# A change to a kernel

A Trainium2 kernel in raw Bass. Each change is traced through the code before it is run; then its result is given, and at the end why.

## The inputs

From the reference program:

~~~python
D_MODEL = 1024
BATCH = 1
SEQ = 512
DEPTH = 2
CHUNK = 64
N_MIXERS = 2
N_MLSTM = (DEPTH + 1) // 2
N_DIFF = DEPTH // 2
M_HEADS = 4
M_DK = D_MODEL // M_HEADS
M_DV = D_MODEL // M_HEADS
M_CONV = 4
M_IN_COLS = 2 * M_HEADS * M_DK + 2 * M_HEADS * M_DV + 2 * M_HEADS
D_HEADS = 8
D_HD = D_MODEL // (2 * D_HEADS)
D_VD = 2 * D_HD
D_IN_COLS = 3 * D_HEADS * D_VD
Q_BLOCK = 128
REL_BUCKETS = 32
REL_MAX_DIST = 128
D_FF = 2816
FFN_CONV = 3
LN_EPS = 1e-5
DEEPNORM_ALPHA = (2.0 * DEPTH) ** 0.25
DEEPNORM_BETA = (8.0 * DEPTH) ** -0.25
CTX_LEN = 256
GRID_W = 64
HEAD_DIM = 64
N_HEADS = D_MODEL // HEAD_DIM
CONV_CH = D_MODEL // 2
FOURIER_CH = D_MODEL // 2
FOURIER_GROUP = 64
CONV_WIDTH = 3
WIN_ROWS = 8
WIN_COLS = 16
D_FF_2 = 4 * D_MODEL
N_MOD = 6
EPS = 1e-6
_drawn_inputs = setup_inputs
def setup_inputs(seed=0):
    out = dict(first_inputs(seed))
    for name, value in second_inputs(seed + 1).items():
        if name != "x":
            out[name + "_2"] = value
    return out
def setup_inputs(seed=0):
    import zlib
    import numpy as np
    out = dict(_drawn_inputs(seed))
    spreads = {}
    factors = {'m_conv_b': 8.0,
     'm_norm_g': 8.0,
     'd_norm_g': 8.0,
     'f_conv_b': 5.436,
     'ctx_2': 24.464,
     'norm_mix_g_2': 5.683,
     'norm_mlp_g_2': 37.688,
     'na_q_g_2': 200.0,
     'na_k_g_2': 200.0,
     'na_rpb_2': 200.0,
     'c_ctx_2': 8.0,
     'na_w_qkv_2': 8.0,
     'na_w_out_2': 8.0}
    for name, (base, spread) in spreads.items():
        noise = np.random.default_rng([zlib.crc32(name.encode()), seed]).standard_normal(out[name].shape)
        drawn = base * np.exp(spread * noise) if base else spread * noise
        out[name] = __import__('jax').numpy.asarray(drawn.astype(out[name].dtype))
    for name, factor in factors.items():
        out[name] = (out[name] * factor).astype(out[name].dtype)
    return out
~~~

## The kernel

This version passes the check below. Parts that the changes do not touch are left out, as marked.

~~~python
from contextlib import ExitStack
import numpy as np
import concourse.bass as bass
from concourse import mybir
F32 = mybir.dt.float32
F32R = mybir.dt.float32r
ALU = mybir.AluOpType
ACT = mybir.ActivationFunctionType
AX = mybir.AxisListType.X
ds = bass.ds
P = 128
D = 1024
KT = D // P
T = 512
C = 256
TC = T + C
FF = 2816
FT = FF // P
MLP_GROUPS = 4
ALPHA = 4.0 ** 0.25
LAMBDA_INIT = 0.8 - 0.6 * float(np.exp(-0.3))
MH, DK = 4, 256
DH, DHD = 8, 64
NH, NHD = 16, 64
GRID = 64
ROWS = T // GRID
WIN = 16
MASKED = -1e30
NA_KEY0 = (0, 64, 192, 256)
NA_STRIP0 = (128, 64, 64, 0)
NA_MASK = (0, 1, 1, 2)
NA_VTILES = (0, 64, 128, 192, 256, 320, 384)
def plan():
    phases, j0, kinds, adas = [], 0, {}, [16]
    def add(kind, n, layer, src, fill, nk=KT, ctx=False, ada=None, **more):
        nonlocal j0
        phases.append(dict(kind=kind, n=n, layer=layer, src=src, fill=fill, nk=nk, ctx=ctx, ada=ada,
                           j0=j0, seen=kinds.get(kind, 0), **more))
        j0 += n
        kinds[kind] = kinds.get(kind, 0) + n
        if ada is not None:
            assert ada == adas[-1]
            adas.append(ada + n)
# ... lines 44 to 47 left out
    def ffn(layer, u_fill, h_fill, ada):
        for g in range(3):
            tiles = min(KT, FT - g * KT)
            up_ada, down_ada = ada[2 * g:2 * g + 2]
            add("up", 2 * tiles, layer, "u", u_fill, ada=up_ada, group=g)
            add("down", KT, layer, "h", h_fill, nk=tiles, ada=down_ada, group=g, last=g == 2, gate=5)
            h_fill += tiles
        return h_fill
# ... lines 56 to 59 left out
    h = ffn(1, 24, h, (140, 156, 164, None, 180, None))
    add("ab", 16, 2, "u", 32, ctx=True)
    add("res2", 8, 2, "o", 16, ctx=True, gate=2)
    def mlp(layer, u_fill, h_fill, ctx):
        for g in range(MLP_GROUPS):
            add("mlp_up", KT, layer, "u", u_fill, ctx=ctx, group=g)
            add("down", KT, layer, "h", h_fill, ctx=ctx, group=g, last=g == 3, gate=5)
            h_fill += KT
        return h_fill
    h = mlp(2, 40, h, True)
    add("na_q", 8, 3, "u", 48)
    add("na_k", 8, 3, "u", 48, ctx=True)
    add("na_v", 8, 3, "u", 48, ctx=True)
    add("res2", 8, 3, "o", 24, gate=2)
    mlp(3, 56, h, False)
    assert adas[-1] == NADA
    return phases, j0
NADA = 4 * 48
PHASES, NJ = plan()
def columns():
    at, n = {}, 0
    for name, width in (("bada", 2 * NADA), ("ln_g", 4 * KT), ("ln_b", 4 * KT),
                        ("mconv_w", 16 * 4), ("mconv_b", 16), ("mnorm_g", KT), ("dnorm_g", KT),
                        ("fconv_w", 2 * 3 * 2 * FT), ("fconv_b", 2 * 2 * FT), ("rms_g", 4 * KT),
                        ("abconv_w", 3 * 4), ("qg", 1), ("kg", 1), ("gate_b", 1), ("eps5", 1), ("eps6", 1)):
        at[name] = (n, n + width)
        n += width
    return at, n
COL, NPRM = columns()
def ada_width(a):
    return 2 if 96 <= a < 164 else 1
def flat(ap):
    return ap.rearrange("p a n -> p (a n)")
class Steps:
    def __init__(self, engine, semaphore):
        self.engine, self.semaphore, self.count, self.offset = engine, semaphore, 0, 0
    def link(self, instruction):
        instruction.then_inc(self.semaphore, 1)
        self.count += 1
        self.engine.wait_ge(self.semaphore, self.offset + self.count)
    def enter(self, i, per):
        self.start, self.per, self.offset = self.count, per, i * per
    def leave(self, rounds):
        assert self.count - self.start == self.per, (self.count - self.start, self.per)
        self.count, self.offset = self.start + rounds * self.per, 0
def at_least(engine, semaphore, value):
    if not (isinstance(value, int) and value <= 0):
        engine.wait_ge(semaphore, value)
def is_first(i):
    return isinstance(i, int) and i == 0
# ... lines 110 to 125 left out
def build(nc, a, out):
    with ExitStack() as stack:
        sem_made = {}
        def S(name):
            if name not in sem_made:
                sem_made[name] = stack.enter_context(nc.semaphore(name))
            return sem_made[name]
        KB = 1024
        base = (nc.sbuf_base + 511) // 512 * 512
        A_X = base
        A_CT = A_X + 16 * KB
        A_B = A_CT + 8 * KB
        A_Y = A_B + 48 * KB
        A_U = A_Y + 24 * KB
        A_W = A_U + 48 * KB
        A_RAW = A_W + 32 * KB
        A_ADA = A_RAW + 8 * KB
        A_T = A_ADA + 8 * KB
        A_C = A_T + 6 * KB
        def at(name, shape, offset, dtype=F32):
            return nc.alloc_sbuf_tensor_at(name, [P] + shape, dtype, offset=offset)
        XT = at("XT", [KT, T], A_X)
        CT = at("CT", [KT, C], A_CT)
        Hh = at("Hh", [KT, TC], A_B, F32R)
        Hl = at("Hl", [KT, TC], A_B + 24 * KB, F32R)
        TG = at("TG", [2, T], A_Y + 16 * KB)
# ... lines 152 to 154 left out
        ZS = at("ZS", [TC], A_U)
        WH = at("WH", [4, KT, P], A_W, F32R)
        WL = at("WL", [4, KT, P], A_W + 16 * KB, F32R)
        RAW = at("RAW", [2, KT, P], A_RAW)
        ADA = at("ADA", [2, D], A_ADA)
        ADA0 = at("ADA0", [8, D], A_B + 16 * KB)
        CB = at("CB", [2, D], A_CT)
        TT = at("TT", [2, TC], A_T)
        RS = at("RS", [TC], A_T)
        UF = at("UF", [KT, TC], A_Y)
        SQ = at("SQ", [KT, T], A_B)
        OH = at("OH", [KT, T], A_B, F32R)
        OL = at("OL", [KT, T], A_B + 16 * KB, F32R)
        o = A_C
        IDENT = at("IDENT", [P], o); o += 512
        MEAN = at("MEAN", [P], o); o += 512
        HALF = at("HALF", [P], o); o += 512
        TRI = at("TRI", [P], o); o += 512
        PRM = at("PRM", [NPRM], o); o += (4 * NPRM + 31) // 32 * 32
        MOD = at("MOD", [NADA, 2], o); o += 8 * NADA
        AD = at("AD", [4, 2], o); o += 32
        G2 = at("G2", [KT, 2], o); o += 64
        B2 = at("B2", [KT, 2], o); o += 64
        GATE = at("GATE", [KT, 2], o); o += 64
        COLS = at("COLS", [32], o); o += 128
        FLOOR = at("FLOOR", [16], o); o += 64
        SS = at("SS", [32], o); o += 128
        RSC = at("RSC", [32], o); o += 128
        SM = at("SM", [64], o); o += 256
        assert o <= nc.sbuf_usable_end, (o, nc.sbuf_usable_end)
        QK = at("QK", [16, T], A_B)
        VX = at("VX", [4, MH, DK + 2], A_B + 32 * KB)
        OS = at("OS", [KT, T], A_B + 49 * KB)
        GW = at("GW", [KT, P], A_B)
        GWh = at("GWh", [KT, P], A_B + 4 * KB, F32R)
        GWl = at("GWl", [KT, P], A_B + 8 * KB, F32R)
        GR = at("GR", [8, T], A_B + 32 * KB)
        GM = at("GM", [3, T], A_B + 65 * KB)
        SEL = nc.alloc_sbuf_tensor_at("SEL", [4, 4, P], F32, offset=A_U + 40 * KB)
        HN = at("HN", [4, D], A_U)
        WT = at("WT", [4, T], A_U + 16 * KB)
        PT = at("PT", [2, 4, T], A_U + 24 * KB)
        QD = at("QD", [16, T], A_B)
        VD = at("VD", [4, D], A_B + 32 * KB)
        STRIP = at("STRIP", [2, T], A_Y)
        DLAM = at("DLAM", [4 * DHD], A_Y + 4 * KB)
        DTMP = at("DTMP", [4 * DHD], A_Y + 5 * KB)
        ZD = at("ZD", [3, 2, T], A_U + 32 * KB)
        PD = at("PD", [2, T], A_U + 24 * KB)
        PTD = at("PTD", [2, T], A_U + 28 * KB)
        AXT = at("AXT", [TC], A_T)
        PRODW = T + C + 3
        APR = at("APR", [PRODW], A_Y + 12 * KB)
        ACV = at("ACV", [PRODW], A_Y + 16 * KB)
        FTT = at("FTT", [4, TC], A_Y)
        OH2 = at("OH2", [KT, TC], A_B, F32R)
        OL2 = at("OL2", [KT, TC], A_B + 24 * KB, F32R)
        FG = at("FG", [6, 4, 2 * P], A_U)
        DCS = at("DCS", [2 * P], A_ADA)
        DX = at("DX", [2, 4, T], A_U + 25 * KB)
        DC = at("DC", [2, 2, C], A_U + 41 * KB)
        QN = at("QN", [KT, T], A_CT)
        VN = at("VN", [9, D], A_B + 8 * KB)
        KN = at("KN", [KT, TC], A_B + 44 * KB)
        ON = at("ON", [4, D], A_U)
        ZN = at("ZN", [3, T], A_U + 40 * KB)
        PN = at("PN", [2, T], A_U + 20 * KB)
        PTN = at("PTN", [2, T], A_U + 24 * KB)
# ... lines 223 to 226 left out
        NST = at("NST", [2, 384], A_U + 28 * KB)
        NBM = at("NBM", [2, 3, 256], A_U + 31 * KB)
        NMK = at("NMK", [3, 256], A_U + 37 * KB)
        NSQ = at("NSQ", [TC], A_B + 68 * KB)
        NRS = at("NRS", [2, TC], A_ADA)
        BANK = [stack.enter_context(nc.psum_tensor(f"bank{b}", [P, T], F32)) for b in range(2)]
        JUNK = stack.enter_context(nc.psum_tensor("junk", [P, 2 * T], F32))
        BANK += [JUNK[:, 0:T], JUNK[:, T:2 * T]]
        BANK += [stack.enter_context(nc.psum_tensor(f"bank{b}", [P, T], F32)) for b in range(4, 8)]
        def banks_of(p):
            return (0, 1, 4, 7) if p["layer"] < 2 else (0, 1)
        def bank_of(p, u):
            b = banks_of(p)
            return BANK[b[u % len(b)]]
        def prm(name, i=0, n=1):
            c = COL[name][0]
            return PRM[:, ds(c + i, n)]
        block = stack.enter_context(nc.Block())
        phases, njobs = PHASES, NJ
        E_READY = {"u": "u_ready", "h": "h_ready", "o": "o_ready"}
        def gate_of(tile, w=0):
            return GATE[:, ds(tile, 1), w:w + 1].rearrange("p a b -> p (a b)")
        def peeled(p):
            return p["j0"] == 0 or (p["seen"] == 0 and p["kind"] in ("v", "up", "na_k", "na_v", "res"))
        def first(p, kind, layer):
            return p["kind"] == kind and p["layer"] == layer and not (p.get("group") or 0)
        NA_J_END = next((p["j0"] for p in PHASES if first(p, "res2", 3)))
# ... lines 254 to 270 left out
        def norm_after(p):
            if p["kind"] == "res" or (p["kind"] == "down" and p["last"] and p["layer"] < 2):
                return "ln", 2 * p["layer"] + (p["kind"] == "down"), False
            if p["kind"] == "res2":
                return "rms", 2 * (p["layer"] - 2) + 1, p["layer"] == 2
            if p["kind"] == "down" and p["last"] and p["layer"] == 2:
                return "rms", 2, True
            return None
        D_J_END = next(p["j0"] for p in PHASES if first(p, "res", 1))
        F_J_END = next(p["j0"] for p in PHASES if first(p, "res2", 2))
        @block.sync
        def _(sp):
            sp.dma_start(CB[:, 0], a["cb"][0]).then_inc(S("cb_land"), 16)
            def load_raw(j, s):
                at_least(sp, S("lo_done"), j - 1)
                sp.dma_start(RAW[:, s], a["wst"][ds(j, 1)].rearrange("a p k n -> (a p) k n"))\
                    .then_inc(S(f"raw_land{s}"), 16)
            def load_ada(j, s):
                at_least(sp, S("ada_done"), j - 1)
                sp.dma_start(ADA[:, s], a["ast"][ds(j, 1)].rearrange("a p n -> (a p) n")).then_inc(S(f"ada_land{s}"), 16)
            for j in range(16):
                at_least(sp, S("ada_done"), j - 7)
                sp.dma_start(ADA0[:, j % 8], a["ast"][j]).then_inc(S(f"ada_begin{j % 8}"), 16)
                if j == 1:
                    sp.dma_start(PRM[:], a["prm"]).then_inc(S("prm_land"), 16)
                if j == 3:
                    sp.dma_start(GW[:], a["gw"]).then_inc(S("gw_land"), 16)
                if j == 7:
                    sp.dma_start(XT[:], a["xt"]).then_inc(S("x_land"), 16)
                if j in (10, 12):
                    load_raw(j // 2 - 5, j // 2 - 5)
            for dst, name in ((IDENT, "ident"), (MEAN, "mean"), (HALF, "half"), (TRI, "tri")):
                sp.dma_start(dst[:], a[name]).then_inc(S("const_land"), 16)
            pending = None
            for n, p in enumerate(phases):
                def body(i, p=p, ada_before=None):
                    for u in range(4):
                        if not (p["j0"] == 0 and is_first(i) and u < 2):
                            load_raw(i * 4 + (p["j0"] + u), u % 2)
                        if ada_before is not None:
                            load_ada(ada_before + u, u % 2)
                        elif not is_first(i) and p["ada"] is not None:
                            load_ada(i * 4 + (p["ada"] - 4 + u), u % 2)
# ... lines 314 to 324 left out
        def norm_pool(pool, p):
            idx = 2 * p["layer"] + (p["kind"] == "down")
            for t in range(KT):
                if idx == 3:
                    pool.wait_ge(S("x_sq0"), t + 1)
                else:
                    pool.wait_ge(S("uf_done"), 8 * UFILL[idx] + t + 1)
                ins = pool.tensor_scalar(XT[:, t], XT[:, t], prm("ln_g", 8 * idx + t), prm("ln_b", 8 * idx + t),
                                         ALU.mult, ALU.add)
                ins.then_inc(S("x_done"), 1)
        UFILL = {0: 1, 1: 2, 2: 3, 3: None}
        @block.gpsimd
        def _(pool):
            def lo(j, s4, s2):
                pool.wait_ge(S("hi_done"), j + 1)
                pool.tensor_tensor(WL[:, s4], RAW[:, s2], WH[:, s4].bitcast(F32), ALU.subtract)\
                    .then_inc(S("lo_done"), 1)
# ... lines 342 to 364 left out
                def body(i, p=p):
                    for u in range(4):
                        lo(i * 4 + (p["j0"] + u), u, u % 2)
# ... lines 368 to 377 left out
        def ffn_gelu(act, j, half):
            act.wait_ge(S("bank_read"), j + 1)
            act.activation(TG[:, half], TG[:, half], ACT.Gelu).then_inc(S("gelu_done"), 1)
        def ffn_hi(act, tile, pair, half):
            act.wait_ge(S("ffn_prod"), pair + 1)
            act.activation(flat(Hh[:, ds(tile, 1), 0:T]), TA2[:, half], ACT.Copy).then_inc(S("h_hi"), 1)
        def ffn_prod(dve, pair, half):
            dve.wait_ge(S("gelu_done"), pair + 1)
            dve.tensor_tensor(TA2[:, half], TA2[:, half], TG[:, half], ALU.mult).then_inc(S("ffn_prod"), 1)
        def ffn_lo(dve, tile, pair, half):
            dve.wait_ge(S("h_hi"), pair + 1)
            dve.tensor_tensor(flat(Hl[:, ds(tile, 1), 0:T]), TA2[:, half], flat(Hh[:, ds(tile, 1), 0:T]).bitcast(F32),
                              ALU.subtract).then_inc(S("h_ready"), 1)
        def ffn_conv(p, i, u):
            c0, b0 = COL["fconv_w"][0] + 3 * 2 * FT * p["layer"], COL["fconv_b"][0] + 2 * FT * p["layer"]
            tile = 8 * p["group"] + u // 2 + FT * (u % 2)
            return lambda tap: PRM[:, ds(i * 6 + (c0 + 3 * tile + tap), 1)], PRM[:, ds(i * 2 + (b0 + tile), 1)]
        def mlstm_squares(act, h):
            for i in range(4):
                act.wait_ge(S("m_h"), 4 * h + i + 1)
                at_least(act, S("act_ss"), 4 * h + i - 1)
                act.activation(TT[:, i % 2, 0:DK], HN[:, i, h * DK:(h + 1) * DK], ACT.Square,
                               accum_out=SS[:, 4 * h + i:4 * h + i + 1]).then_inc(S("act_ss"), 1)
        def load_strip(act, h):
            act.dma_start(STRIP[:, h % 2], a["strip"][h]).then_inc(S(f"strip_land{h % 2}"), 16)
        def load_nstrip(act, h):
            act.dma_start(NST[:, h % 2], a["nstrip"][h]).then_inc(S(f"nstrip_land{h % 2}"), 16)
        def diff_exp(act, it):
            n_keys = P * (it % 4 + 1)
            act.wait_ge(S("d_max"), it + 1)
            for c in range(2):
                m, q = 8 + 4 * (it % 2) + c, 16 + 4 * (it % 2) + c
                act.activation(ZD[:, it % 3, c, 0:n_keys], ZD[:, it % 3, c, 0:n_keys], ACT.Exp, bias=SM[:, m:m + 1],
                               accum_out=SM[:, q:q + 1]).then_inc(S("d_exp"), 1)
        def diff_square(act, it):
            h, b = divmod(it, 4)
            act.wait_ge(S("d_av"), it + 1)
            at_least(act, S("d_sq"), it - 1)
            act.activation(ON[:, b, h * P:(h + 1) * P], BANK[6 + it % 2][:, 0:P], ACT.Copy)
            act.activation(TT[:, it % 2, 0:P], BANK[6 + it % 2][:, 0:P], ACT.Square,
                           accum_out=SS[:, 8 * b + h:8 * b + h + 1]).then_inc(S("d_sq"), 1)
        def head_norm_act(act, i, u, s0):
            src, w = (KN, TC) if s0 else (QN, T)
            step = i * 4 + (s0 + u)
            at_least(act, S("n_ms"), step)
            act.activation(NSQ[:, 0:w], flat(src[:, ds(i * 4 + u, 1), 0:w]), ACT.Square).then_inc(S("n_sq"), 1)
            act.wait_ge(S("n_ms"), step + 1)
            at_least(act, S("n_scaled"), step - 1)
            ins = act.activation(NRS[:, u % 2, 0:T], BANK[4][:], ACT.Sqrt, bias=prm("eps6"))
            if s0:
                ins = act.activation(NRS[:, u % 2, T:TC], BANK[7][:, 256:512], ACT.Sqrt, bias=prm("eps6"))
            ins.then_inc(S("n_root"), 1)
# ... lines 430 to 435 left out
            def split_hi(t):
                if t == 1:
                    act.wait_ge(S("n_scaled"), 2 * KT)
                if t >= 2:
                    act.wait_ge(S("n_score"), 8 * (t - 1))
                act.activation(QNh[t % 2][:], QN[:, t], ACT.Copy)
                act.activation(KNh[:, t % 2], KN[:, t], ACT.Copy).then_inc(S("n_hi"), 1)
# ... lines 443 to 445 left out
            def context_scores(it):
                act.wait_ge(S("n_score"), it + 1)
                if it >= 3:
                    act.wait_ge(S("n_exp"), it - 2)
                act.activation(ZN[:, it % 3, 256:512], BANK[2 + it % 2][:, 0:C], ACT.Copy).then_inc(S("n_zc"), 1)
            def numerators(it):
                act.wait_ge(S("n_max"), it + 1)
                if it >= 2:
                    act.wait_ge(S("n_turned"), it - 1)
                act.activation(PN[:, it % 2], ZN[:, it % 3], ACT.Exp, bias=SM[:, 8 + it % 2:9 + it % 2],
                               accum_out=SM[:, 16 + it % 2:17 + it % 2]).then_inc(S("n_exp"), 1)
# ... lines 457 to 480 left out
        def after_act(act, p, ln_act, rms_act, steps):
            what = norm_after(p)
            is_last = p is phases[-1]
            if what is None:
                return
            if what[0] == "ln":
                ln_act(p, what[1])
                if what[1] == 3 and not is_last:
                    rms_act(0, True)
            elif not is_last:
                rms_act(what[1], what[2])
        @block.scalar
        def _(act):
            steps = Steps(act, S("act_step"))
            def round_hi(j, u):
                at_least(act, S("pe_job"), j - 3)
                act.wait_ge(S(f"raw_land{u % 2}"), j // 2 * 16 + 16)
                act.activation(WH[:, u], RAW[:, u % 2], ACT.Copy).then_inc(S("hi_done"), 1)
            def round_next(i, p, u):
                c = p["j0"] + u + 3
                if isinstance(i, int):
                    j = 4 * i + c
                    if j < njobs:
                        round_hi(j, j % 4)
                    return
                act.wait_ge(S("pe_job"), i * 4 + (c - 3))
                act.wait_ge(S(f"raw_land{c % 2}"), i * 32 + (c // 2 * 16 + 16))
                act.activation(WH[:, c % 4], RAW[:, c % 2], ACT.Copy).then_inc(S("hi_done"), 1)
# ... lines 509 to 524 left out
            def ln_act(p, idx):
# ... lines 526 to 530 left out
                for t in range(KT):
                    act.wait_ge(S("centred"), 8 * k + t + 1)
                    act.activation(SQ[:, t], XT[:, t], ACT.Square).then_inc(S("squared"), 1)
                act.wait_ge(S("var_sum"), k + 1)
                act.activation(RS[:, 0:T], BANK[6][:], ACT.Sqrt, bias=prm("eps5")).then_inc(S("std_done"), 1)
# ... lines 536 to 640 left out
            for n, p in enumerate(phases):
# ... lines 642 to 720 left out
                def body(i, p=p):
                    for u in range(4):
                        round_next(i, p, u)
                        epilogue(i, p, u)
# ... lines 725 to 733 left out
                after_act(act, p, ln_act, rms_act, steps)
        def turn_out(pe, src, count, ready, done, banks, free):
            for t in range(KT):
                if t >= len(banks):
                    pe.wait_ge(S(free), t - len(banks) + 1)
                for b in range(4):
                    pe.wait_ge(S(ready), count(t, b))
                    mm = pe.transpose(BANK[banks[t % len(banks)]][:, b * P:(b + 1) * P], src[:, b, t * P:(t + 1) * P], IDENT[:])
                mm.then_inc(S(done), 1)
        def mlstm_pe(pe):
# ... lines 744 to 746 left out
            def av(h):
                for i in range(4):
                    n = 4 * h + i
                    pe.wait_ge(S("m_pt"), n + 1)
                    if n >= 2:
                        pe.wait_ge(S("m_h"), n - 1)
                    for s in range(i + 1):
                        mm = pe.matmul(BANK[4 + i % 2][:, 0:DK + 1], PT[:, h % 2, s, (i - s) * P:(i - s + 1) * P],
                                       VX[:, s, h, 0:DK + 1], start=s == 0, stop=s == i)
                    mm.then_inc(S("m_av"), 1)
            for h in range(MH):
# ... lines 758 to 761 left out
                else:
                    pe.wait_ge(S("sel_land"), 16)
                pe.matmul(BANK[6 + h % 2][:], SEL[0:4, h], GM[0:4, 0], start=True, stop=True).then_inc(S("m_mb"), 1)
                for s in range(4):
                    if h >= 1:
# ... lines 767 to 775 left out
        def diff_pe(pe):
            pe.wait_ge(S("bank_read"), D_J_END)
            pe.wait_ge(S("v_out"), 16)
            def scores(it):
                h, b = divmod(it, 4)
                for c in range(2):
                    if it >= 2:
                        pe.wait_ge(S("strip_used"), it - 1)
                    mm = pe.matmul(BANK[2 * (it % 2) + c][:, 0:P * (b + 1)], QD[64 * c:64 * c + 64, h, b * P:(b + 1) * P],
                                   QD[64 * c:64 * c + 64, 8 + h, 0:P * (b + 1)], start=True, stop=True)
                mm.then_inc(S("d_score"), 1)
            def turn(it):
                h, b = divmod(it, 4)
                pe.wait_ge(S("d_p"), it + 1)
                if it >= 2:
                    pe.wait_ge(S("d_pt"), it - 1)
                for s in range(b + 1):
                    mm = pe.transpose(BANK[4 + it % 2][:, s * P:(s + 1) * P], PD[:, it % 2, s * P:(s + 1) * P], IDENT[:])
                mm.then_inc(S("d_turned"), 1)
            def av(it):
                h, b = divmod(it, 4)
                pe.wait_ge(S("d_pt"), it + 1)
                if it >= 2:
                    pe.wait_ge(S("d_sq"), it - 1)
                for s in range(b + 1):
                    mm = pe.matmul(BANK[6 + it % 2][:, 0:P], PTD[:, it % 2, s * P:(s + 1) * P], VD[:, s, h * P:(h + 1) * P],
                                   start=s == 0, stop=s == b)
                mm.then_inc(S("d_av"), 1)
# ... lines 804 to 814 left out
        def fourier_pe(pe):
            pe.wait_ge(S("bank_read"), F_J_END)
            pe.wait_ge(S("dcs_land"), 16)
            for it in range(12):
# ... lines 819 to 821 left out
                for q in range(2):
                    mm = pe.matmul(BANK[4 + it % 4][:, q * 256:(q + 1) * 256], FTT[:, 2 * half + q, i_ * P:(i_ + 1) * P],
                                   DCS[:], start=True, stop=True)
                mm.then_inc(S("f_first"), 1)
            pe.wait_ge(S("f_g_act"), 6)
# ... lines 827 to 845 left out
                    pe.wait_ge(S("nz_done"), it - 1)
                t, q = h // 2, slice(b * P, (b + 1) * P)
                if it % 8 == 0:
                    pe.wait_ge(S("n_lo"), t + 1)
                for bank, keys in ((it % 2, slice(NA_KEY0[b], NA_KEY0[b] + 256)), (2 + it % 2, slice(T, TC))):
                    passes = ((QNh[t % 2][r, q], KNh[r, t % 2, keys]), (QNh[t % 2][r, q], KNl[r, t, keys]),
                              (QNl[r, t, q], KNh[r, t % 2, keys]))
                    for m, (w, x) in enumerate(passes):
                        mm = pe.matmul(BANK[bank][:, 0:256], w, x, start=m == 0, stop=m == 2)
                mm.then_inc(S("n_score"), 1)
            def turn(it):
                pe.wait_ge(S("n_exp"), it + 1)
                if it >= 2:
                    pe.wait_ge(S("n_pt"), it - 1)
                for s in range(4):
                    mm = pe.transpose(BANK[4 + it % 2][:, s * P:(s + 1) * P], PN[:, it % 2, s * P:(s + 1) * P], IDENT[:])
                mm.then_inc(S("n_turned"), 1)
            def av(it):
                h, b = divmod(it, 4)
                pe.wait_ge(S("n_pt"), it + 1)
                if it >= 2:
                    pe.wait_ge(S("n_o"), it - 1)
                t = h // 2
                v0 = NA_VTILES.index(NA_KEY0[b])
                v1 = NA_VTILES.index(NA_KEY0[b] + P)
                for s, tile in enumerate((v0, v1, 7, 8)):
                    mm = pe.matmul(BANK[6 + it % 2][:, 0:P], PTN[:, it % 2, s * P:(s + 1) * P], VN[:, tile, t * P:(t + 1) * P],
                                   start=s == 0, stop=s == 3)
                mm.then_inc(S("n_av"), 1)
            n = NH * 4
            scores(0)
            scores(1)
            pe.wait_ge(S("vn_out"), 3 * KT)
            for it in range(n):
                if it + 2 < n:
                    scores(it + 2)
                turn(it)
                if it >= 1:
                    av(it - 1)
            av(n - 1)
            turn_out(pe, ON, lambda t, b: 64, "n_o", "n_back", (4, 5, 6, 7), "o_lo_na")
        @block.tensor
        def _(pe):
            pe.wait_ge(S("gate_lo"), 1)
            for k in range(KT):
                pe.wait_ge(S("u_ready"), k + 1)
                for m, (w, x) in enumerate(((GWh, Uh), (GWh, Ul), (GWl, Uh))):
                    mm = pe.matmul(BANK[2][:], w[:, k], x[:, k, 0:T], start=k == 0 and m == 0, stop=k == KT - 1 and m == 2)
            mm.then_inc(S("gates_pe"), 1)
            def v_turn(i, p, u):
                kind = p["kind"]
                j = i * 4 + (p["j0"] + u)
                jj = i * 4 + (p["seen"] + u)
                pe.wait_ge(S("bank_read"), j + 1)
                if kind == "v":
                    at_least(pe, S("v_out"), jj - 1)
                    for b in range(4):
                        mm = pe.transpose(BANK[5 + u % 2][:, b * P:(b + 1) * P], TT[:, u % 2, b * P:(b + 1) * P], IDENT[:])
                else:
                    at_least(pe, S("vn_out"), 3 * jj)
                    pe.wait_ge(S("n_root"), i * 4 + (8 + u + 1))
                    starts = NA_VTILES + (T, T + P)
                    for b, s0 in enumerate(starts):
                        mm = pe.transpose(BANK[5 + b // 4][:, (b % 4) * P:(b % 4 + 1) * P], TT[:, u % 2, s0:s0 + P], IDENT[:])
                mm.then_inc(S("v_turned" + kind), 1)
            def head_norm_pe(i, p, u):
                isv = p["kind"] == "na_v"
                step = i * 4 + (8 * isv + u)
                pe.wait_ge(S("n_sq"), step + 1)
                at_least(pe, S("n_root"), step)
                mm = pe.matmul(BANK[4][:], HALF[:], NSQ[:, 0:T], start=True, stop=True)
                if isv:
                    at_least(pe, S("vn_out"), i * 12 + 3 * u)
                    mm = pe.matmul(BANK[7][:, 256:512], HALF[:], NSQ[:, T:TC], start=True, stop=True)
                mm.then_inc(S("n_ms"), 1)
            def stream(i, p):
                for u in range(4):
                    j = i * 4 + (p["j0"] + u)
                    pe.wait_ge(S("lo_done"), j + 1)
                    at_least(pe, S("bank_read"), j + 1 - len(banks_of(p)))
                    ready = S(E_READY[p["src"]])
                    xh, xl = {"u": (Uh, Ul), "h": (Hh, Hl), "o": (OH2, OL2) if p["layer"] == 2 else (OH, OL)}[p["src"]]
                    for k in range(p["nk"]):
                        if k == 5 and p["kind"] in ("na_k", "na_v") and not (u == 0 and is_first(i)):
                            head_norm_pe(i, p, u - 1)
                        pe.wait_ge(ready, p["fill"] + k + 1)
                        st, en = k == 0, k == p["nk"] - 1
                        for m, (w, x) in enumerate(((WH, xh), (WH, xl), (WL, xh))):
                            mm = pe.matmul(bank_of(p, u)[:], w[:, u, k], x[:, k, 0:T], start=st and m == 0, stop=en and m == 2)
                            if p["ctx"]:
                                mm = pe.matmul(BANK[2 + u % 2][:, 0:C], w[:, u, k], x[:, k, T:TC],
                                               start=st and m == 0, stop=en and m == 2)
                    mm.then_inc(S("pe_job"), 1)
                    if p["kind"] in ("v", "na_v") and not (u == 0 and is_first(i)):
                        v_turn(i, p, u - 1)
            def ln_pe(idx):
                pe.wait_ge(S("z_sum"), idx + 1)
                pe.matmul(BANK[5][:], MEAN[:], ZS[:, 0:T], start=True, stop=True).then_inc(S("mean_sum"), 1)
                if idx == 3:
                    for t in range(KT):
                        pe.wait_ge(S("ctx_sq"), t + 1)
                        pe.matmul(BANK[3][:, 0:C], MEAN[:], UF[:, t, T:TC], start=t == 0, stop=t == KT - 1)
                for t in range(KT):
                    pe.wait_ge(S("squared"), 8 * idx + t + 1)
                    mm = pe.matmul(BANK[6][:], MEAN[:], SQ[:, t], start=t == 0, stop=t == KT - 1)
                mm.then_inc(S("var_sum"), 1)
            def rms_pe(k, ctx):
                pe.wait_ge(S("zsq_sum"), k)
                mm = pe.matmul(BANK[5][:], MEAN[:], ZS[:, 0:T], start=True, stop=True)
                if ctx:
                    mm = pe.matmul(BANK[6][:, 0:C], MEAN[:], ZS[:, T:TC], start=True, stop=True)
                mm.then_inc(S("ms_sum"), 1)
            for n, p in enumerate(phases):
                if first(p, "v", 0):
                    pe.wait_ge(S("const_land"), 16 * 4)
                    pe.wait_ge(S("gate_rows"), 1)
                    for q in range(2):
                        for b in range(4):
                            mm = pe.transpose(BANK[2][:, 16 * q + 4 * b:16 * q + 4 * b + 4], GM[0:4, 1 + q, b * P:(b + 1) * P],
                                              IDENT[0:4, 0:4])
                    mm.then_inc(S("gate_cols_pe"), 1)
                if first(p, "res", 0):
                    mlstm_pe(pe)
                if first(p, "res", 1):
                    diff_pe(pe)
                if first(p, "res2", 2):
                    fourier_pe(pe)
                if first(p, "res2", 3):
                    neighbourhood_pe(pe)
                rounds(pe, p["n"] // 4, lambda i, p=p: stream(i, p), peel=peeled(p) or p["kind"] in ("v", "na_v", "na_k"))
                if p["kind"] in ("na_k", "na_v"):
                    head_norm_pe(p["n"] // 4 - 1, p, 3)
                if p["kind"] in ("v", "na_v"):
                    v_turn(p["n"] // 4 - 1, p, 3)
                what = norm_after(p)
                if what and what[0] == "ln":
                    ln_pe(what[1])
                    if what[1] == 3 and p is not phases[-1]:
                        for t in range(KT):
                            pe.wait_ge(S("x_sq0"), t + 1)
                            mm = pe.matmul(BANK[5][:], MEAN[:], UF[:, t, 0:T], start=t == 0, stop=t == KT - 1)
                        mm.then_inc(S("ms_sum"), 1)
                elif what and p is not phases[-1]:
                    rms_pe(what[1], what[2])
        @block.vector
        def _(dve):
            steps = Steps(dve, S("dve_step"))
            link = steps.link
            def mod(layer, vec, w=0, n=1):
                m0 = layer * 48 + vec * 8
                return MOD[:, m0:m0 + 8, w:w + n]
            def ada_sum(i, a0, u, tile):
                if u == 0:
                    at_least(dve, S("ada_evac"), i + a0 // 4)
                if ada_width(a0) == 2:
                    dve.wait_ge(S("ada_done"), i * 4 + (a0 + u))
                    dve.tensor_tensor_reduce(JUNK[:], tile, CB[:, 0], 1.0, 0.0, ALU.mult, ALU.add, AD[:, u, 0:1])
                    dve.tensor_tensor_reduce(tile, tile, CB[:, 1], 1.0, 0.0, ALU.mult, ALU.add, AD[:, u, 1:2])\
                        .then_inc(S("ada_done"), 1)
                else:
                    dve.tensor_tensor_reduce(tile, tile, CB[:, 0], 1.0, 0.0, ALU.mult, ALU.add, AD[:, u, 0:1])\
                        .then_inc(S("ada_done"), 1)
            def ada_job(i, a0, u):
                dve.wait_ge(S(f"ada_land{u % 2}"), i * 32 + (16 * ((a0 - 16 + u) // 2) + 16))
                ada_sum(i, a0, u, ADA[:, u % 2])
            def ada_out(i, a0):
                w = ada_width(a0)
                dve.wait_ge(S("ada_done"), i * 4 + (a0 + 4))
                dve.tensor_tensor(MOD[:, ds(i * 4 + a0, 4), 0:w], AD[:, :, 0:w],
                                  PRM[:, ds(i * 8 + (COL["bada"][0] + 2 * a0), 8)].rearrange("p (a b) -> p a b", b=2)[:, :, 0:w],
                                  ALU.add).then_inc(S("ada_evac"), 1)
            def ln_gains(layer, vec, idx):
                dve.wait_ge(S("ada_evac"), 12 * (layer + 1))
                g, b = (PRM[:, COL[n][0] + 8 * idx:COL[n][0] + 8 * idx + 8].rearrange("p (t a) -> p t a", a=1) for n in ("ln_g", "ln_b"))
                link(dve.tensor_scalar(G2[:, :, 1:2], mod(layer, vec + 1), 1.0, None, ALU.add))
                link(dve.tensor_tensor(B2[:, :, 0:1], G2[:, :, 1:2], b, ALU.mult))
                link(dve.tensor_tensor(B2[:, :, 0:1], B2[:, :, 0:1], mod(layer, vec), ALU.add))
                link(dve.tensor_tensor(G2[:, :, 0:1], G2[:, :, 1:2], g, ALU.mult))
            def rms_gains(layer, vec, idx):
                dve.wait_ge(S("ada_evac"), 12 * (layer + 1))
                c0 = COL["rms_g"][0] + 8 * idx
                n = 1 if (layer, vec) == (3, 3) else 2
                link(dve.tensor_scalar(G2[:, :, 0:n], mod(layer, vec + 1, 0, n), 1.0, None, ALU.add))
                for w in range(n):
                    link(dve.tensor_tensor(G2[:, :, w:w + 1], G2[:, :, w:w + 1],
                                           PRM[:, c0:c0 + 8].rearrange("p (t a) -> p t a", a=1), ALU.mult))
                link(dve.tensor_copy(B2[:, :, 0:n], mod(layer, vec, 0, n)))
            def u_lo(fill, ctx=False):
                w = TC if ctx else T
                for t in range(KT):
                    dve.wait_ge(S("uf_done"), 8 * fill + t + 1)
                    dve.tensor_tensor(Ul[:, t, 0:w], UF[:, t, 0:w], Uh[:, t, 0:w].bitcast(F32), ALU.subtract)\
                        .then_inc(S("u_ready"), 1)
            dve.wait_ge(S("prm_land"), 16)
            dve.wait_ge(S("cb_ready"), 1)
            for g in range(4):
                for u in range(4):
                    j = 4 * g + u
                    dve.wait_ge(S(f"ada_begin{j % 8}"), 16 * (j // 8 + 1))
                    ada_sum(g, 0, u, ADA0[:, j % 8])
                ada_out(g, 0)
            dve.wait_ge(S("ada_evac"), 4)
            link(dve.tensor_scalar(G2[:, :, 0:1], mod(0, 1), 1.0, None, ALU.add))
            dve.tensor_copy(B2[:, :, 0:1], mod(0, 0)).then_inc(S("g2_done"), 1)
            u_lo(0)
            dve.wait_ge(S("gates_pe"), 1)
            gb = COL["gate_b"][0]
            link(dve.tensor_scalar(GR[0:4, 0], BANK[2][0:4, :], PRM[0:4, gb:gb + 1], None, ALU.add))
            link(dve.tensor_scalar(GR[0:4, 5], BANK[2][32:36, :], PRM[32:36, gb:gb + 1], None, ALU.add))
            dve.scalar_tensor_tensor(out=GR[0:4, 1], in0=GR[0:4, 5], scalar=-1.0, in1=GR[0:4, 5], op0=ALU.mult, op1=ALU.min)\
                .then_inc(S("gate_abs"), 1)
            link(dve.tensor_scalar(GR[0:4, 4], GR[0:4, 5], 0.0, None, ALU.min))
            dve.wait_ge(S("gate_ln"), 1)
            link(dve.tensor_tensor(GR[0:4, 6], GR[0:4, 4], GR[0:4, 3], ALU.subtract))
            link(dve.tensor_tensor_scan(GR[0:4, 7], GR[0:4, 6], GR[0:4, 6], 0.0, ALU.add, ALU.bypass))
            link(dve.tensor_tensor(GM[0:4, 1], GR[0:4, 0], GR[0:4, 7], ALU.subtract))
            link(dve.tensor_tensor_scan(GM[0:4, 0], GM[0:4, 1], GM[0:4, 1], 0.0, ALU.max, ALU.bypass))
            dve.tensor_tensor(GM[0:4, 2], GR[0:4, 7], GM[0:4, 0], ALU.add).then_inc(S("gate_rows"), 1)
            dve.wait_ge(S("gate_rows"), 1)
            link(dve.memset(VX[:, :, :, DK:DK + 2], 1.0))
            def conv(dst, bank, taps, weight, bias, begun=False):
                if not begun:
                    link(dve.tensor_scalar(dst, bank[:], weight(taps - 1), bias, ALU.mult, ALU.add))
                for back in range(1, taps):
                    ins = dve.scalar_tensor_tensor(out=dst[:, back:T], in0=bank[:, 0:T - back], scalar=weight(taps - 1 - back),
                                                   in1=dst[:, back:T], op0=ALU.mult, op1=ALU.add)
                    if back < taps - 1:
                        link(ins)
                ins.then_inc(S("bank_read"), 1)
            def sum_x(jl):
                link(dve.tensor_tensor(ZS[:, 0:T], ZS[:, 0:T], flat(XT[:, ds(jl, 1)]), ALU.add))
            def residual_begin(i, p, u):
                jl = i * 4 + u
                dve.wait_ge(S("bank_read"), i * 4 + (p["j0"] + u + 1))
                dve.scalar_tensor_tensor(out=flat(XT[:, ds(jl, 1)]), in0=flat(XT[:, ds(jl, 1)]), scalar=ALPHA, in1=TT[:, u % 2, 0:T],
                                         op0=ALU.mult, op1=ALU.add).then_inc(S("y_used"), 1)
                if p["kind"] == "res":
                    dve.wait_ge(S("y_used"), i * 4 + (p["ybase"] + u + 1))
                    sum_x(jl)
            def residual(i, p, u, bank, cbank):
                jl, j = i * 4 + u, i * 4 + (p["j0"] + u)
                dve.wait_ge(S("pe_job"), j + 1)
                ins = dve.scalar_tensor_tensor(out=flat(XT[:, ds(jl, 1)]), in0=bank[:], scalar=gate_of(jl),
                                               in1=flat(XT[:, ds(jl, 1)]), op0=ALU.mult, op1=ALU.add)
                if p["ctx"]:
                    ins = dve.scalar_tensor_tensor(out=flat(CT[:, ds(jl, 1)]), in0=cbank[:, 0:C], scalar=gate_of(jl, 1),
                                                   in1=flat(CT[:, ds(jl, 1)]), op0=ALU.mult, op1=ALU.add)
                ins.then_inc(S("bank_read"), 1)
                dve.wait_ge(S("bank_read"), j + 1)
            def square_sum(i, p, u):
                w = TC if p["ctx"] else T
                sq = i * 4 + (p["sqbase"] + u)
                dve.sem_inc(S("x_tile"), 1)
                dve.wait_ge(S("x_sq"), sq + 1)
                link(dve.tensor_tensor(ZS[:, 0:w], ZS[:, 0:w], TT[:, 1, 0:w], ALU.add))
            def epilogue(i, p, u):
                kind = p["kind"]
# ... lines 1103 to 1107 left out
                if kind == "qk":
                    dve.wait_ge(S("pe_job"), j + 1)
                    at_least(dve, S("silu_done"), jj - 1)
                    conv(TT[:, u % 2, 0:T], bank, 4, lambda k: PRM[:, ds(i * 16 + (COL["mconv_w"][0] + 4 * u + k), 1)],
                         prm("mconv_b", jl))
                elif kind == "v":
                    dve.wait_ge(S("v_turnedv"), jj + 1)
                    src = BANK[5 + u % 2][:].rearrange("p (b n) -> p b n", b=4)
                    if p["layer"] == 0:
                        head, half = i * 2 + u // 2, u % 2
                        dst = VX[:, :, ds(head, 1), half * P:(half + 1) * P].rearrange("p b a n -> p b (a n)")
                    else:
                        dst = VD[:, :, ds(jl * P, P)]
                    dve.tensor_copy(dst, src).then_inc(S("v_out"), 1)
                elif kind == "na_k":
                    head_norm_dve(i, u, 0)
# ... lines 1124 to 1130 left out
                elif kind == "up":
                    half, pair = u // 2, i * 2 + (p["seen"] // 2 + u // 2)
                    dve.wait_ge(S("tap_done"), jj + 1)
                    conv((TG if u % 2 else TA2)[:, half], bank, 3, *ffn_conv(p, i, u), begun=True)
                    if not (is_first(i) and half == 0):
                        if u % 2 == 0:
# ... lines 1137 to 1160 left out
                elif kind == "ab":
                    if u == 1:
# ... lines 1163 to 1167 left out
                        dve.sem_inc(S("ab_prod"), 1)
                        wc = lambda k: PRM[:, ds(i * 3 + (COL["abconv_w"][0] + k), 1)]
                        n = PRODW - 2
                        link(dve.tensor_scalar(ACV[:, 1:1 + n], APR[:, 0:n], wc(0), None, ALU.mult))
# ... lines 1172 to 1186 left out
            def head_norm_dve(i, u, s0):
                src, w = (KN, TC) if s0 else (QN, T)
                dve.wait_ge(S("n_root"), i * 4 + (s0 + u + 1))
                link(dve.reciprocal(NRS[:, u % 2, 0:w], NRS[:, u % 2, 0:w]))
                tile = flat(src[:, ds(i * 4 + u, 1), 0:w])
                dve.scalar_tensor_tensor(out=tile, in0=tile, scalar=prm("kg") if s0 else SM[:, 40:41], in1=NRS[:, u % 2, 0:w],
                                         op0=ALU.mult, op1=ALU.mult).then_inc(S("n_scaled"), 1)
            def links(p):
                kind = p["kind"]
                ends = kind in ("res", "res2") or (kind == "down" and p["last"] and p["layer"] < 3)
                return {"qk": 3 * 4, "up": 4, "ab": 4 + 3, "na_k": 4, "na_v": 4}.get(kind, 4 if ends else 0)
            def before_res(p):
                dve.wait_ge(S("ada_evac"), 12 * (p["layer"] + 1))
                if p["layer"] < 2 and (p["kind"] == "down" or p["layer"] == 1):
                    dve.wait_ge(S("x_done"), 8 * (2 * p["layer"] + (p["kind"] == "down")))
                w = 2 if p["layer"] == 2 else 1
                link(dve.tensor_scalar(GATE[:, :, 0:w], mod(p["layer"], p["gate"], 0, w), 1.0 if p["layer"] < 2 else 0.0, None, ALU.add))
                dve.sem_inc(S("gate_ready"), 1)
# ... lines 1205 to 1223 left out
            def lo_one(fill, t, ctx=False):
                w = TC if ctx else T
                dve.wait_ge(S("uf_done"), 8 * fill + t + 1)
                dve.tensor_tensor(Ul[:, t, 0:w], UF[:, t, 0:w], Uh[:, t, 0:w].bitcast(F32), ALU.subtract).then_inc(S("u_ready"), 1)
# ... lines 1228 to 1246 left out
                def out_of(h):
                    for i in range(4):
                        n = 4 * h + i
                        dve.wait_ge(S("m_av"), n + 1)
                        bank = BANK[4 + i % 2]
                        link(dve.scalar_tensor_tensor(out=SM[:, 0:1], in0=bank[:, DK:DK + 1], scalar=-1.0,
                                                      in1=FLOOR[:, 4 * i + h:4 * i + h + 1], op0=ALU.mult, op1=ALU.max))
                        link(dve.tensor_tensor(SM[:, 0:1], SM[:, 0:1], bank[:, DK:DK + 1], ALU.max))
                        link(dve.reciprocal(SM[:, 1:2], SM[:, 0:1]))
                        dve.tensor_scalar(HN[:, i, h * DK:(h + 1) * DK], bank[:, 0:DK], SM[:, 1:2], None, ALU.mult).then_inc(S("m_h"), 1)
# ... lines 1257 to 1286 left out
            def diff_dve():
# ... lines 1288 to 1295 left out
                def logits(it):
# ... lines 1297 to 1306 left out
                    m = 8 + 4 * (it % 2)
                    dve.tensor_reduce(SM[:, m:m + 2], ZD[:, it % 3, :, 0:n], AX, ALU.max, negate=True).then_inc(S("d_max"), 1)
                def diff(it):
                    h, b = divmod(it, 4)
                    n = P * (b + 1)
                    dve.wait_ge(S("d_exp"), 2 * it + 2)
                    if it >= 2:
                        dve.wait_ge(S("d_turned"), it - 1)
                    q = 16 + 4 * (it % 2)
                    r = 24 + 4 * (it % 2)
                    link(dve.reciprocal(SM[:, r:r + 2], SM[:, q:q + 2]))
                    link(dve.tensor_scalar(PD[:, it % 2, 0:n], ZD[:, it % 3, 1, 0:n], SM[:, r + 1:r + 2], SM[:, 4:5], ALU.mult, ALU.mult))
                    dve.scalar_tensor_tensor(out=PD[:, it % 2, 0:n], in0=ZD[:, it % 3, 0, 0:n], scalar=SM[:, r:r + 1], in1=PD[:, it % 2, 0:n],
                                             op0=ALU.mult, op1=ALU.add).then_inc(S("d_p"), 1)
# ... lines 1321 to 1328 left out
                link(dve.reciprocal(RSC[:], RSC[:]))
                link(dve.tensor_scalar(SM[:, 32:40], PRM[:, COL["dnorm_g"][0]:COL["dnorm_g"][1]], 1.0 - LAMBDA_INIT, None, ALU.mult))
                for h in range(DH):
                    for b in range(4):
# ... lines 1333 to 1357 left out
            def neighbourhood_dve():
                def logits(it):
                    h, b = divmod(it, 4)
                    dve.wait_ge(S("n_score"), it + 1)
                    if b == 0:
                        dve.wait_ge(S("nbias_done"), h + 1)
                    if it >= 3:
                        dve.wait_ge(S("n_exp"), it - 2)
                    dve.tensor_tensor(ZN[:, it % 3, 0:256], BANK[it % 2][:, 0:256], NBM[:, h % 2, NA_MASK[b]], ALU.add)\
                        .then_inc(S("nz_done"), 1)
                    dve.wait_ge(S("nz_done"), it + 1)
                    dve.wait_ge(S("n_zc"), it + 1)
                    dve.tensor_reduce(SM[:, 8 + it % 2:9 + it % 2], ZN[:, it % 3], AX, ALU.max, negate=True).then_inc(S("n_max"), 1)
                def out_of(it):
                    h, b = divmod(it, 4)
                    dve.wait_ge(S("n_exp"), it + 1)
                    link(dve.reciprocal(SM[:, 24 + it % 4:25 + it % 4], SM[:, 16 + it % 2:17 + it % 2]))
                def store(it):
                    h, b = divmod(it, 4)
                    dve.wait_ge(S("n_av"), it + 1)
                    dve.tensor_scalar(ON[:, b, h * NHD:(h + 1) * NHD], BANK[6 + it % 2][:, h % 2 * NHD:(h % 2 + 1) * NHD], SM[:, 24 + it % 4:25 + it % 4],
                                      None, ALU.mult).then_inc(S("n_o"), 1)
# ... lines 1380 to 1397 left out
            for n, p in enumerate(phases):
# ... lines 1399 to 1419 left out
                if p["kind"] in ("res", "res2") or (p["kind"] == "down" and p["last"]):
                    link(dve.memset(ZS[:], 0.0))
                def body(i, p=p):
                    for u in range(4):
                        if p["ada"] is not None:
                            ada_job(i, p["ada"], u)
                        epilogue(i, p, u)
                    if p["ada"] is not None:
                        ada_out(i, p["ada"])
# ... lines 1429 to 1437 left out
                if what and what[0] == "ln":
                    ln(p, what[1], None)
                    if what[1] == 3:
                        if not is_last:
                            rms(0, 2, 0, 0, True)
                elif what and not is_last:
                    k = what[1]
                    if k == 1:
                        rms(1, 2, 3, 2, True)
                    elif k == 2:
                        rms(2, 3, 0, 1, True)
                    else:
                        rms(3, 3, 3, 3, False)
def feature_columns(v):
    return v.reshape(-1, P).T
def jobs(w, row_tiles, col_tiles):
    k, n = w.shape
    blocks = w.reshape(k // P, P, n // P, P)
    out = np.zeros((len(col_tiles), P, KT, P), w.dtype)
    for i, c in enumerate(col_tiles):
        out[i, :, :len(row_tiles)] = blocks[row_tiles, :, c].transpose(1, 0, 2)
    return out
def bucket(rel):
    n = -rel
    large = 8 + (np.log(np.maximum(np.abs(n), 1).astype(np.float32) / np.float32(8)) / np.float32(np.log(16.0))
                 * np.float32(8)).astype(np.int32)
    return np.where(n < 0, 16, 0) + np.where(np.abs(n) < 8, np.abs(n), np.minimum(large, 15))
# ... lines 1465 to 1472 left out
    def ffn(l):
        for g in range(3):
            tiles = list(range(8 * g, min(8 * g + 8, FT)))
            st.append(jobs(i["f_w_up"][l], every, [c for t in tiles for c in (t, FT + t)]))
            st.append(jobs(i["f_w_down"][l], tiles, range(KT)))
    def mlp(l):
        for g in range(MLP_GROUPS):
            st.append(jobs(i["mlp_w1_2"][l], every, range(8 * g, 8 * g + 8)))
            st.append(jobs(i["mlp_w2_2"][l], list(range(8 * g, 8 * g + 8)), range(KT)))
# ... lines 1482 to 1498 left out
    def put(name, v):
        prm[:, COL[name][0]:COL[name][1]] = v.reshape(P, -1)
# ... lines 1501 to 1550 left out
def kernel(**inputs):
    import concourse.bacc as _bacc
    from concourse.bass_utils import run_bass_kernel_spmd as _run
    arrays = layout({k: np.asarray(v) for k, v in inputs.items()})
    nc = _bacc.Bacc("TRN2", target_bir_lowering=False, num_devices=1)
    tensors = {name: nc.dram_tensor(f"in_{name}", v.shape, mybir.dt.from_np(v.dtype), kind="ExternalInput").ap()
               for name, v in arrays.items()}
    out = nc.dram_tensor("out_xt", (P, KT, T), F32, kind="ExternalOutput").ap()
    build(nc, tensors, out)
    r = _run(nc, [{f"in_{name}": v for name, v in arrays.items()}], core_ids=[0])
    xt = r.results[0]["out_xt"]
    return np.ascontiguousarray(xt.transpose(1, 0, 2).reshape(D, T).T)[None]
~~~

## The check

Each version is built for the chip and then run in the instruction-level simulator with its race detector on. The run must end, and the outputs must be finite and agree with the reference within bounds. A version can fail by a data race, a semaphore race, a deadlock, NaN or inf, wrong values, a read of memory that it has not written, or a refusal by the build. The simulator fills memory that was never written with NaN and refuses most reads of bytes that still belong to an earlier tile. The race detector takes semaphore waits and drains, with what follows from them, as order. Queue order serves between TensorE's matmuls and transposes, except in the row-tile case below; on another engine it does not order a compute instruction's write after an earlier compute instruction's read, whatever the distance. It also counts as data races, when nothing orders them, two engines on one PSUM bank and 32-partition quadrant, reads included; two matmuls from different row tiles of one tiling mode into one bank and quadrant; and two Pool instructions in which different Q7 cores both read or both write the same 16 partitions, the cores being counted from each operand's start partition. A wait on an engine's compute instruction covers its earlier compute instructions. Most reads of SBUF or PSUM bytes last written under another tensor's name are refused, padding included.

## Change 1, to the kernel above

~~~diff
--- before.py
+++ after.py
@@ -938,6 +938,9 @@
                     mm.then_inc(S("pe_job"), 1)
                     if p["kind"] in ("v", "na_v") and not (u == 0 and is_first(i)):
                         v_turn(i, p, u - 1)
+            def stay_warm(n, src):
+                for _ in range(n):
+                    pe.matmul(BANK[4][:], MEAN[:], src, start=True, stop=True)
             def ln_pe(idx):
                 pe.wait_ge(S("z_sum"), idx + 1)
                 pe.matmul(BANK[5][:], MEAN[:], ZS[:, 0:T], start=True, stop=True).then_inc(S("mean_sum"), 1)
@@ -949,12 +952,14 @@
                     pe.wait_ge(S("squared"), 8 * idx + t + 1)
                     mm = pe.matmul(BANK[6][:], MEAN[:], SQ[:, t], start=t == 0, stop=t == KT - 1)
                 mm.then_inc(S("var_sum"), 1)
+                stay_warm(5 if idx == 3 else 8, SQ[:, KT - 1])
             def rms_pe(k, ctx):
                 pe.wait_ge(S("zsq_sum"), k)
                 mm = pe.matmul(BANK[5][:], MEAN[:], ZS[:, 0:T], start=True, stop=True)
                 if ctx:
                     mm = pe.matmul(BANK[6][:, 0:C], MEAN[:], ZS[:, T:TC], start=True, stop=True)
                 mm.then_inc(S("ms_sum"), 1)
+                stay_warm(8, ZS[:, 0:T])
             for n, p in enumerate(phases):
                 if first(p, "v", 0):
                     pe.wait_ge(S("const_land"), 16 * 4)
@@ -985,6 +990,7 @@
                             pe.wait_ge(S("x_sq0"), t + 1)
                             mm = pe.matmul(BANK[5][:], MEAN[:], UF[:, t, 0:T], start=t == 0, stop=t == KT - 1)
                         mm.then_inc(S("ms_sum"), 1)
+                        stay_warm(8, SQ[:, KT - 1])
                 elif what and p is not phases[-1]:
                     rms_pe(what[1], what[2])
         @block.vector
~~~

### Trace

1. The hunks.
 - Hunk 1 adds `stay_warm(n, src)`: n matmuls on PE into `BANK[4][:]`, weights `MEAN`, moving operand `src`. It has no wait and no increment.
 - Hunk 2 calls it at the end of `ln_pe`, 8 times (5 for idx 3), reading `SQ[:, 7]`, after the `var_sum` increment.
 - Hunk 2 also calls it at the end of `rms_pe`, 8 times, reading `ZS[:, 0:T]`, after the `ms_sum` increment.
 - Hunk 3 calls it 8 times after the idx 3 `ms_sum`, reading `SQ[:, 7]`.

2. Are the operands legal? `MEAN` is [128,128] F32 and `src` is [128,512] F32, both in SBUF. The output is 512 fp32, exactly one 2 KiB bank. The existing `pe.matmul(BANK[6][:], MEAN[:], SQ[:, t], ...)` has the same shapes. No rule is broken and no space is added.

3. Could `BANK[4]` hold something still needed, or collide with a reader? In layers 0 and 1, `banks_of` gives (0, 1, 4, 7), so unit u=2 uses bank 4. In the last round of a `res` or `down` phase, DVE reads it in `residual` and then waits `bank_read` j+1. `ln_pe` begins with `pe.wait_ge(S("z_sum"), idx + 1)`; the z sum needs all eight X tiles, hence the u=2 reads too. The next stream writes bank 4 from the same PE queue with `start=True`, so leftovers are cleared. In layers 2 and 3 the streams' job matmuls use only 0 and 1 plus the context banks 2 and 3. Mixer readers of bank 4 precede the `o` tiles that the `res2` streams consumed. The norms use 5 and 6 (and 3 for context). Bank 4 holds.

4. Does the `SQ[:, 7]` read in `ln_pe` meet a later writer? `SQ` tile 7 lies at A_B+14 KiB to A_B+16 KiB. It was written by ACT, and `pe.wait_ge(S("squared"), 8 * idx + 7 + 1)` precedes the read. After idx 0 and 2 comes `up`; its `ffn_hi` writes `Hh`, at A_B, but only behind `ffn_prod`, `gelu_done`, and `bank_read`, which follow a `pe_job` of the new phase. That PE increment stands later in the queue than `stay_warm`, and a wait on it covers earlier PE work. After idx 1, `QD` at A_B is likewise filled from job results. For this source, ordered.

5. Idx 3: the second call reads `SQ[:, 7]` after `x_sq0` reaches 8. The squares consumed there sit in `UF`, at A_Y, so `SQ` keeps its own name. The bodies of `rms` and `rms_act` are partly left out; no printed line puts a write there.

6. What does `rms_pe` read? `ZS = at("ZS", [TC], A_U)`: 768 × 4 = 3072 bytes, A_U to A_U+3 KiB; the read takes its first 2048 bytes. The declarations of `Uh` and `Ul` are in the left-out lines 152 to 154. The map reserves A_U to A_W, 48 KiB, and two [8, 768] 4-byte tensors fill exactly 24 + 24 KiB; A_B, A_Y and A_W are occupied by H, UF and W. So one of the pair starts at A_U and its tile 0 lies over `ZS`. That placement is inferred from the sizes.

7. Does anything order the `ZS` reads before tile 0 of u is rewritten? Take k=1, after `res2` of layer 2. PE: wait `zsq_sum` 1, matmul on `ZS` into bank 5, context matmul into bank 6 with `ms_sum` +1, then eight more `ZS` reads with no increment. The normalisation waits for `ms_sum`, takes the root, scales `UF`, and writes `Uh` and `Ul` (`u_lo` or `lo_one` gives `u_ready`). The `ms_sum` increment belongs to the instruction before the eight, so it says nothing about them.

8. Could a hidden line wait on a later PE increment? The next phase is `mlp_up` with `src` "u", fill 40. Its first PE increment is `pe_job` after k=7, and each k needs `pe.wait_ge(ready, p["fill"] + k + 1)`. All eight tiles of u must be written before that. A writer of u tile 0 waiting on that `pe_job` would deadlock, so no PE semaphore can cover the eight reads. Queue order does not reach from PE to ACT or DVE.

9. Middle and last trips, k=2 (before layer 3) and k=3 (before `mlp(3, ...)`): for k=2 the next phase is `na_q`, source "u" at fill 48; for k=3 it is `mlp_up` at fill 56. The same gap appears each time. Previously the last `ZS` reader carried, or preceded, the `ms_sum` increment, which protected the overwrite.

10. Weighing: banks, operands and `SQ` reads close. The uncovered accesses are the eight `ZS` reads against the write of u tile 0 at A_U, first met at k=1. The Trainium skill's "Architecture — The Big Picture" says engines run in parallel and synchronise only through semaphores. The data is discarded in bank 4, so values would probably stand, but the race detector should report it. Forecast: a data race.

Verdict before the run: it fails with a data race (chance of passing: 4 in 100).

### Result

The version read memory that it had not written, or went out of bounds.

~~~text
RuntimeError: Attempt to read data for sbuf tensor ZS_57 (id: 14) accessed memory that's potentially conflicting with
  - Uh_55 (line 146, 
~~~

## Trying a fix

Steps 6 to 8 found this fault: `ZS_57` (id 14) is the eight trailing reads' source, and `Uh_55` (its line 146, cut there) overwrites it at `A_U`. All three `rms_pe` calls need a source never rewritten; `PRM[:, 0:T]` keeps the width.

~~~diff
--- before.py
+++ after.py
@@ -960,5 +960,5 @@
                     mm = pe.matmul(BANK[6][:, 0:C], MEAN[:], ZS[:, T:TC], start=True, stop=True)
                 mm.then_inc(S("ms_sum"), 1)
-                stay_warm(8, ZS[:, 0:T])
+                stay_warm(8, PRM[:, 0:T])
             for n, p in enumerate(phases):
                 if first(p, "v", 0):
~~~

`columns()` gives `PRM` 945 columns, so 512 fit and the eight matmuls keep their shape. One DMA fills it; the vector engine waits on `prm_land` before the work that releases PE, and no printed line rewrites it. Counts and space do not change. The risk left is a second fault at the `SQ` calls or in bank 4, where left-out lines matter; the printed orders there hold, so passing is likely. Chance of passing: 88 in 100.

The patched version passed the check.

The run confirms that the changed source clears the refused read and that the `SQ` calls and bank 4 pass with it; it was not run on a chip. The patch cures the fault, adds no wait and keeps all the added matmuls. "need a source never rewritten" asks too much: `SQ` is rewritten by later norms and passes, so a source need only stay whole through its last added read, with any later write ordered after that read, for example by a wait on a PE increment that comes later in the queue. No other printed place needs mending.

## Why change 1 failed

The deciding rule is the check's own: most reads of SBUF or PSUM bytes last written under another tensor's name are refused, the added matmuls' reads among them. Before the change, the last `ZS` read of `rms_pe` carried `mm.then_inc(S("ms_sum"), 1)`. That the writers of u wait for this increment is inferred, since the bodies of the norm are partly left out. The change put eight `ZS` reads after the increment, and it does not cover them.

On a chip the stray data would reach only `BANK[4]`. Later users open it with `start=True` or a transpose, which overwrite, so outputs should stand (not run).

The trace in hindsight. Steps 6 to 9 reached the cause. Step 10 went wrong. It concluded that "the race detector should report it" and did not follow the case where the write comes first. Step 6 had already found two names on one address, so a refused read was a candidate from that point. Step 3 also seems to name the wrong reader for a `res` phase: the `res` branch stands in `residual_begin`, which waits on `bank_read` and then reads `TT`, so the bank had been read before that. The lines that choose the helper are left out, and the conclusion on bank 4 holds.

The timing also pointed there. The Trainium skill's TensorE page gives about 216 ns warm and 427 ns cold per back-to-back 512-column bf16 matmul. Eight take about 1.7 to 3.4 µs, and it gives these figures for bf16, not fp32. A ScalarE activation over 512 columns with a pointer bias takes about 0.7 µs by the ScalarE page. The writer of `Uh` could therefore arrive before the last reads. Some of the work between `ms_sum` and that write is left out, so the figures do not settle the order, but a refused read had to be weighed beside a race.

The patched version passed with the `SQ` calls as they were, which agrees with steps 4 and 5.

To carry over. When reads are added after the increment that released a buffer, and the buffer's bytes carry another tensor's name, follow both orders: if the other name's write can come before the read, this simulator may refuse the read before any race is reported.
